# A change to a kernel

A Trainium2 kernel in Tile for eight cores. Each change is traced through the code before it is run; then its result is given, and at the end why.

## The inputs

From the reference program:

~~~python
D_MODEL = 1024
BATCH = 1
SEQ = 1024
DEPTH = 1
CHUNK = 64
N_META = 16
BLOCK = math.gcd(N_META, CHUNK)
N_MIXERS = 2
N_LAYERS_A = (DEPTH + N_MIXERS - 1) // N_MIXERS
N_LAYERS_B = DEPTH // N_MIXERS
EPS = 1e-6
D_FF = 2816
A_HEADS = 8
A_DK = D_MODEL // 2 // A_HEADS
A_DV = D_MODEL // A_HEADS
A_CONV = 4
A_QK = A_HEADS * A_DK
A_V = A_HEADS * A_DV
A_COLS = 2 * A_QK + 2 * A_V + 2 * A_HEADS
B_HEADS = 8
B_DK = 128
B_DV = D_MODEL // B_HEADS
B_F = B_HEADS * B_DK
B_I = B_HEADS * B_DV
B_COLS = 2 * B_F + 2 * B_I
kernel_name = 'hybrid_mlstm_hgrn2_macaron_trunk'
_drawn_inputs = setup_float32
def setup_float32(seed: int = 0) -> dict:
    key = jax.random.key(0)
    ks = jax.random.split(key, 16)
    f32 = jnp.float32
    x = jax.random.normal(ks[0], (BATCH, SEQ, D_MODEL), f32)
    meta_tokens = jax.random.normal(ks[1], (N_META, D_MODEL), f32)
    norm_gains = 1.0 + 0.1 * jax.random.normal(ks[2], (DEPTH, 6, D_MODEL), f32)
    ffn_w_in = jax.random.normal(ks[3], (DEPTH, 2, D_MODEL, 2 * D_FF), f32) * D_MODEL ** -0.5
    ffn_w_out = jax.random.normal(ks[4], (DEPTH, 2, D_FF, D_MODEL), f32) * D_FF ** -0.5
    a_w_in = jax.random.normal(ks[5], (N_LAYERS_A, D_MODEL, A_COLS), f32) * D_MODEL ** -0.5
    a_conv_w = jax.random.normal(ks[6], (N_LAYERS_A, A_CONV, 2 * A_QK), f32) * A_CONV ** -0.5
    a_conv_b = 0.01 * jax.random.normal(ks[7], (N_LAYERS_A, 2 * A_QK), f32)
    i_bias = 0.1 * jax.random.normal(ks[8], (N_LAYERS_A, A_HEADS), f32)
    f_bias_a = jnp.linspace(3.0, 6.0, A_HEADS, dtype=f32)[None, :] + 0.1 * jax.random.normal(ks[9], (N_LAYERS_A, A_HEADS), f32)
    a_gate_b = jnp.concatenate([i_bias, f_bias_a], axis=-1)
    a_w_out = jax.random.normal(ks[10], (N_LAYERS_A, A_V, D_MODEL), f32) * A_V ** -0.5
    b_w_in = jax.random.normal(ks[11], (N_LAYERS_B, D_MODEL, B_COLS), f32) * D_MODEL ** -0.5
    b_f_bias = 0.1 * jax.random.normal(ks[12], (N_LAYERS_B, B_F), f32)
    b_lb_raw = 0.5 * jax.random.normal(ks[13], (DEPTH, B_F), f32)
    b_g_norm = 1.0 + 0.1 * jax.random.normal(ks[14], (N_LAYERS_B, B_I), f32)
    b_w_out = jax.random.normal(ks[15], (N_LAYERS_B, B_I, D_MODEL), f32) * B_I ** -0.5
    return {'x': x, 'meta_tokens': meta_tokens, 'norm_gains': norm_gains, 'ffn_w_in': ffn_w_in,
            'ffn_w_out': ffn_w_out, 'a_w_in': a_w_in, 'a_conv_w': a_conv_w, 'a_conv_b': a_conv_b,
            'a_gate_b': a_gate_b, 'a_w_out': a_w_out, 'b_w_in': b_w_in, 'b_f_bias': b_f_bias,
            'b_lb_raw': b_lb_raw, 'b_g_norm': b_g_norm, 'b_w_out': b_w_out}
def setup_float32(seed=0):
    import zlib
    import numpy as np
    out = dict(_drawn_inputs(seed))
    spreads = {}
    factors = {'a_conv_b': 3.946}
    for name, (base, spread) in spreads.items():
        noise = np.random.default_rng([zlib.crc32(name.encode()), seed]).standard_normal(out[name].shape)
        drawn = base * np.exp(spread * noise) if base else spread * noise
        out[name] = __import__('jax').numpy.asarray(drawn.astype(out[name].dtype))
    for name, factor in factors.items():
        out[name] = (out[name] * factor).astype(out[name].dtype)
    return out
def setup_inputs():
    return {k: jnp.asarray(v).astype(jnp.bfloat16) for k, v in setup_float32(0).items()}
~~~

## The kernel

This version passes the check below. Parts that the changes do not touch are left out, as marked.

~~~python
import contextlib
import math
from concourse import mybir
import concourse.bass as bass
from concourse.libnrt import ArmIdentity
from concourse.replica_groups import get_dma_mask_from_physical
BF = mybir.dt.bfloat16
F32 = mybir.dt.float32
AF = mybir.ActivationFunctionType
ALU = mybir.AluOpType
ET = mybir.EngineType
GROUPS = [list(range(8))]
D = 1024
EPS = 1e-6
KSCALE = 8.0
NEG = -1.0e30
def core_at(arm, logical):
    return next(a.pa for a in (ArmIdentity(k, n=512) for k in range(512))
                if a.logical == logical and a.node_id_4 == arm.node_id_4)
def target(arm):
    return core_at(arm, arm.logical - arm.logical % 8)
def input_shard_spec():
    return {}
def bc(ap, axis, n):
    v = ap.unsqueeze(axis)
    shape = list(v.shape)
    shape[axis] = n
    return v.to_broadcast(shape)
def kernel(tc, ins, outs):
# ... lines 30 to 33 left out
    MT = [128, 128, 96]
    stack = contextlib.ExitStack()
    with stack:
# ... lines 37 to 41 left out
        def bank(name):
            return pp.tile([128, 512], F32, name=name, tag="bank")
# ... lines 44 to 46 left out
        ident = cp.tile([128, 128], BF, name="ident")
        identf = cp.tile([128, 128], F32, name="identf")
        ones_d = cp.tile([128, 128], BF, name="ones_d")
        ones_2d = cp.tile([128, 128], BF, name="ones_2d")
        onesf = cp.tile([128, 128], F32, name="onesf")
        eps = cp.tile([128, 1], F32, name="eps")
        mhalf = cp.tile([128, 1], F32, name="mhalf")
        tiny = cp.tile([128, 1], F32, name="tiny")
        logk = cp.tile([128, 1], F32, name="logk")
        nc.scalar.preload_act_table_set("silu_and_others")
        nc.vector.memset(ones_d[:], 1.0 / D)
        nc.vector.memset(identf[:], 1.0)
        nc.gpsimd.affine_select(identf[:], identf[:], [[-1, 128]], ALU.is_equal, 0.0, base=0, channel_multiplier=1)
        nc.vector.memset(eps[:], EPS)
        nc.vector.memset(mhalf[:], -0.5)
# ... lines 62 to 66 left out
        NR = [8, 8, 6]
        recv = [actp.tile([128, NR[m], 130], BF, name=f"recv{m}") for m in range(3)]
        zr = actp.tile([8, 2, 130], F32, name="zr")
        zq = actp.tile([128, 8, 130], BF, name="zq")
        vr = actp.tile([128, 8, 130], BF, name="vr")
        yr = actp.tile([128, 8, 128], BF, name="yr")
# ... lines 73 to 75 left out
        def exchange(i, dst, src, pattern="R p S f -> S p R f"):
            inc = cc.remote_dma_broadcast_einops(dst, src, remote_sem=cc.sems[i], rearrange=pattern)
            cc.wait_inc(cc.sems[i], inc, acquire=[dst])
        def warm(n):
            w = bank("warm")
            for _ in range(n):
                nc.tensor.matmul(w[:, 0:128], lhsT=ones_d[:], rhs=ones_d[:], start=True, stop=True, skip_group_check=True)
# ... lines 83 to 85 left out
        win0 = sp_.tile([128, 8, 2, 352], BF, name="win0")
        def xtile(name, n=128):
            return sp_.tile([128, 1024], BF, name=name, tag="xt", bufs=8)
        xt = [xtile("x0"), xtile("x1")]
        BL = [(0, 2), (2, 5), (5, 8)]
        BN = [128 * (b - a) + (16 if b == 8 else 0) for a, b in BL]
        u1T = [sp_.tile([128, 8, n], BF, name=f"u1T{i}") for i, n in enumerate(BN)]
# ... lines 93 to 96 left out
        graw = sp_.tile([48, 128], BF, name="graw")
# ... lines 98 to 110 left out
        cw = cp.tile([5, 128], BF, name="cw")
        gb = cp.tile([8, 2], BF, name="gb")
        small = [(xom[0:2], meta[bass.ds(pid * 2, 2), :])]
        for g in range(2):
            small.append((gb[:, g:g + 1], ins["a_gate_b"][0, bass.ds(pid + 8 * g, 1)].partition_broadcast(8)))
        for half in range(2):
            sl = bass.ds(pid * 64 + 512 * half, 64)
            small.append((cw[0:4, 64 * half:64 * half + 64], ins["a_conv_w"][0, :, sl]))
            small.append((cw[4:5, 64 * half:64 * half + 64], ins["a_conv_b"][0:1, sl]))
        wgr = cp.tile([128, 8, 16], BF, name="wgr")
        aw = ins["a_w_in"][0].rearrange("(k p) f -> p k f", p=128)
        nc.sync.dma_start(out=wgr[:], in_=aw[:, :, 3072:3088])
        NW = 23
        last, gate = [], []
        def wload(dst, src):
            i = nc.sync.dma_start(out=dst, in_=src)
            last.append(i)
            if gate:
                tc.add_manual_dep(
                    i.ins, gate.pop().ins.name,
                    mybir.DependencyInfo(mybir.DependencyClass.Sync, mybir.DependencyReason.DATA), reason="gate")
            depth = 3 if 40 < len(last) < 73 else 5
            if len(last) > depth:
                tc.add_manual_dep(
                    i.ins, last[-1 - depth].ins.name,
                    mybir.DependencyInfo(mybir.DependencyClass.Sync, mybir.DependencyReason.DATA), reason="depth")
        def unit(name):
            return wp.tile([128, 2048], BF, name=name, tag="W", bufs=NW)
# ... lines 139 to 155 left out
        for c in range(12):
            w = unit(f"ain{c}")[:].rearrange("p (k f) -> p k f", k=8)
            ain.append(w)
            for hf in range(2):
                wload(w[:, 4 * hf:4 * hf + 4], aw[:, 4 * hf:4 * hf + 4, 256 * c:256 * c + 256])
        g5 = cp.tile([128, 1024], BF, name="g5")
# ... lines 162 to 164 left out
        for q in range(4):
            w = unit(f"aout{q}")[:].rearrange("p (k d) -> p k d", k=2)
            aout.append(w)
            for j in range(2):
                wload(w[:, j], aov[:, 2 * q + j])
# ... lines 170 to 172 left out
        def load_win2(p):
            us = []
            for q in range(2):
                w = unit(f"wi2_{p}_{q}")[:].rearrange("p (k h f) -> p k h f", k=4, h=2)
                us.append(w)
                for h in range(2):
                    wload(w[:, :, h], src2[:, 4 * q:4 * q + 4, h, 256 * p:256 * p + 256])
            win2.append(us)
        def load_wout2(p):
            w = unit(f"wo2_{p}")[:].rearrange("p (f d) -> p f d", f=2)
            wout2.append(w)
            for j in range(2):
                wload(w[:, j], src3[:, 2 * p + j])
# ... lines 186 to 189 left out
        gT = cp.tile([128, 6, 8], F32, name="gT")
        g1h = cp.tile([128, 8], F32, name="g1h")
# ... lines 192 to 194 left out
        def gains():
            nc.vector.tensor_copy(gT[:].rearrange("p a b -> p (a b)"), gpsb[:, 0:48])
            nc.vector.tensor_scalar(g1h[:], gT[:, 1], 0.5, None, ALU.mult)
            nc.vector.tensor_scalar(gT[:, 0], gT[:, 0], math.sqrt(D), None, ALU.mult)
        def norm_a(src, n, split=0):
            ss = work.tile([128, 2], F32, name="ss", bufs=9)
            rs = work.tile([128, 1], F32, name="rs", bufs=9)
            if split:
                sq = work.tile([128, 1024], BF, name="sq", bufs=1)
                nc.scalar.activation(sq[:n, 0:split], src[:, 0:split], AF.Square, accum_out=ss[:n, 0:1])
            if split < 1024:
                sqd = work.tile([128, 1024], BF, name="sqd", tag="xs", bufs=3)
                nc.vector.scalar_tensor_tensor(sqd[:n, split:1024], src[:, split:1024], 1.0, src[:, split:1024],
                                               ALU.mult, ALU.mult, accum_out=ss[:n, 1:2])
            if 0 < split < 1024:
                nc.gpsimd.tensor_scalar(rs[:n], ss[:n, 0:1], ss[:n, 1:2], D * EPS, ALU.add, ALU.add)
            else:
                c = 1 if split == 0 else 0
                nc.gpsimd.tensor_scalar(rs[:n], ss[:n, c:c + 1], D * EPS, None, ALU.add)
            nc.gpsimd.tensor_tensor(rs[:n], rs[:n], mhalf[:n], ALU.pow)
            return rs
        xs, tps = {}, {}
        def scale(t, src, n):
            xs[t] = work.tile([128, 1024], BF, name="xs", tag="xs", bufs=3)
            if t == "m":
                nc.scalar.activation(xs[t][:n], src, AF.Copy, scale=rs[t][:n])
            else:
                nc.vector.tensor_scalar(xs[t][:n], src, rs[t][:n], None, ALU.mult)
        def trans(t, n):
            tp = bank("tp")
            tps[t] = tp[:].bitcast(BF).rearrange("p (k t) -> p k t", k=8)
            for k in range(8):
                nc.tensor.transpose(tps[t][:, k, 0:n], xs[t][:n, 128 * k:128 * k + 128], ident[:n, :n])
        def blk(t):
            return 0 if t < 2 else (1 if t < 5 else 2)
        def evac(t, k0=0, k1=8):
            if t == "m":
                nc.vector.tensor_copy(u1T[2][:, :, 384:400], tps[t][:, :, 0:16])
            else:
                b = blk(t)
                c = 128 * (t - BL[b][0])
                nc.vector.tensor_copy(u1T[b][:, k0:k1, c:c + 128], tps[t][:, k0:k1])
        def sc(t):
            scale(t, xt[t][:], 128)
        def tr(t):
            trans(t, 128)
        def fold(k):
            nc.vector.tensor_scalar(win0[:, k], win0[:, k], gT[:, 0, k:k + 1], None, ALU.mult)
        acts = [actp.tile([128, 8, 130], BF, name=f"act{m}", tag=f"act{m}") for m in range(3)]
        def piece_mm(m, b, pg, pu, k):
            M = MT[m]
            for h, ps in ((0, pg), (1, pu)):
                nc.tensor.matmul(ps[:M, 0:BN[b]], lhsT=win0[:, k, h, 128 * m:128 * m + M], rhs=u1T[b][:, k],
                                 start=(k == 0), stop=(k == 7))
        def piece_ev(m, b, pg, pu):
            s0, s1 = BL[b]
            n = 128 * (s1 - s0)
            M = MT[m]
            sg = work.tile([128, 512], BF, name="sg", bufs=3)
# ... lines 254 to 263 left out
        def b0_mm(k):
            for m in range(3):
                piece_mm(m, 0, *b0[m], k)
        def norm_t(t):
            rs[t] = norm_a(xt[t][:], 128, 1024)
# ... lines 269 to 329 left out
        xoT = cp.tile([128, 8, 130], BF, name="xoT")
# ... lines 331 to 340 left out
        def prep_res(n):
            rg = work.tile([128, 8, 130], BF, name="rg", tag="rg", bufs=1)
            rsq = work.tile([128, 8, 130], BF, name="rsq", tag="rsq", bufs=1)
            return rg, rsq
        def res_sum(rsq, n):
            sp = bank("sa")
            for d in range(8):
                nc.tensor.matmul(sp[:, 0:n], lhsT=ones_d[:], rhs=rsq[:, d, 0:n], start=(d == 0), stop=(d == 7))
            A = work.tile([128, 130], F32, name="A", tag="A", bufs=2)
            return A, lambda: nc.vector.tensor_scalar(A[:, 0:n], sp[:, 0:n], EPS, None, ALU.add)
        YG = [(0, 2), (2, 4), (4, 6), (6, 7), (7, 8)]
        DY = [(j, d - a) for j, (a, b) in enumerate(YG) for d in range(a, b)]
        def post_norm(mm, ybanks, gy, gu, res, rg, A, n, name):
            ysq = work.tile([128, 8, 130], BF, name="ysq", bufs=1)
            yg = work.tile([128, 8, 130], BF, name="yg", bufs=1)
            yx = work.tile([128, 8, 130], BF, name="yx", bufs=1)
            ygq = work.tile([128, 8, 130], BF, name="ygq", bufs=1)
            ygg = work.tile([128, 8, 130], BF, name="ygg", bufs=1)
            sp = bank("sums")
            sq = bank("sumq")
            def sumq(j):
                for d in range(*YG[j]):
                    nc.tensor.matmul(sq[:, 0:n], lhsT=ones_d[:], rhs=ysq[:, d, 0:n],
                                     start=(d == 0), stop=(d == 7), skip_group_check=True)
            def sums(j):
                for i, (st, src) in enumerate(((ones_2d, yx), (ones_d, ygq))):
                    for d in range(*YG[j]):
                        nc.tensor.matmul(sp[:, n * i:n * i + n], lhsT=st[:], rhs=src[:, d, 0:n],
                                         start=(d == 0 and i == 0), stop=(d == 7), skip_group_check=True)
            t = work.tile([128, 8, 130], BF, name="tt", bufs=1)
            ln = work.tile([128, 130], F32, name="ln")
            w = work.tile([128, 130], BF, name="w")
            r = work.tile([128, 130], BF, name="r")
            tq = work.tile([128, 130], F32, name="tq")
            last = len(YG) - 1
            def sl(j):
                return slice(*YG[j])
            def first(j):
                d0, d1 = YG[j]
                v = ybanks[j][:, 0:(d1 - d0) * n].rearrange("p (d t) -> p d t", t=n)
                nc.scalar.activation(ysq[:, sl(j), 0:n], v, AF.Square)
                nc.vector.tensor_tensor(yg[:, sl(j), 0:n], v, bc(gy[:, sl(j)], 2, n), ALU.mult)
            def second(j):
                if j == last:
                    nc.vector.tensor_tensor(ygq[:, sl(j), 0:n], yg[:, sl(j), 0:n], yg[:, sl(j), 0:n], ALU.mult)
                else:
                    nc.scalar.activation(ygq[:, sl(j), 0:n], yg[:, sl(j), 0:n], AF.Square)
                nc.vector.tensor_tensor(yx[:, sl(j), 0:n], yg[:, sl(j), 0:n], res[:, sl(j)], ALU.mult)
                nc.gpsimd.tensor_tensor(ygg[:, sl(j), 0:n], yg[:, sl(j), 0:n], bc(gu[:, sl(j)], 2, n), ALU.mult)
            for j in range(last + 1):
                mm(j)
# ... lines 392 to 406 left out
            nc.vector.scalar_tensor_tensor(tq[:, 0:n], sq[:, 0:n], EPS, A[:, 0:n], ALU.add, ALU.mult)
            def tmul(eng, d0, d1):
                eng.tensor_tensor(t[:, d0:d1, 0:n], rg[:, d0:d1, 0:n], bc(w[:, 0:n], 1, d1 - d0), ALU.mult)
            def tadd(eng, d0, d1):
                eng.tensor_tensor(t[:, d0:d1, 0:n], t[:, d0:d1, 0:n], ygg[:, d0:d1, 0:n], ALU.add)
            s2 = work.tile([128, 130], F32, name="s2")
            tmul(nc.gpsimd, 6, 8)
            tadd(nc.gpsimd, 6, 8)
            tmul(nc.vector, 0, 2)
            tmul(nc.vector, 2, 4)
# ... lines 417 to 424 left out
            ln2 = work.tile([128, 130], F32, name="ln2")
            rho = cp.tile([128, n], BF, name="rho" + name)
# ... lines 427 to 429 left out
            rr = work.tile([128, 130], F32, name="rr")
            nc.scalar.activation(rr[:, 0:n], ln[:, 0:n], AF.Exp, scale=-1.0)
            h = cp.tile([128, 8, n], BF, name="h" + name)
            def h_fn():
                nc.vector.tensor_tensor(h[:], yg[:, :, 0:n], bc(r[:, 0:n], 1, 8), ALU.mult)
                nc.vector.tensor_tensor(h[:], h[:], res, ALU.add)
                A = work.tile([128, 130], F32, name="A", tag="A", bufs=2)
                nc.vector.tensor_tensor(A[:, 0:n], s2[:, 0:n], rr[:, 0:n], ALU.mult)
                return h, A
# ... lines 439 to 441 left out
        mx = mstack.enter_context(tc.sbuf_pool(name="mx", bufs=1, reuse_waits="tile"))
        cmask = mx.tile([128, 128], BF, name="cmask")
        nc.gpsimd.memset(cmask[:], 0.0)
        nc.gpsimd.affine_select(cmask[:], cmask[:], [[1, 128]], ALU.is_ge, -NEG, base=0, channel_multiplier=-1)
        sup8 = mx.tile([8, 8], F32, name="sup8")
        nc.gpsimd.memset(sup8[:], 1.0)
        nc.gpsimd.affine_select(sup8[:], sup8[:], [[1, 8]], ALU.is_gt, 0.0, base=0, channel_multiplier=-1)
        sel8 = mx.tile([8, 8, 128], BF, name="sel8")
        nc.vector.tensor_copy(sel8[:], bc(identf[0:8, 0:8], 2, 128))
        gbf = mx.tile([8, 2], F32, name="gbf")
        nc.vector.tensor_copy(gbf[:], gb[:])
        zero8 = mx.tile([128, 130], F32, name="zero8")
# ... lines 454 to 457 left out
        cwc = mx.tile([128, 5], F32, name="cwc")
        nc.vector.tensor_copy(cwc[:], cwpb[:, 0:5])
        cdiag = mx.tile([128, 4, 128], BF, name="cdiag")
        for j in range(4):
            nc.vector.tensor_scalar(cdiag[:, j], ident[:], cwc[:, j:j + 1], None, ALU.mult)
        v1 = mx.tile([128, 8, 129], BF, name="v1")
        vm = mx.tile([16, 129], BF, name="vm")
        nc.gpsimd.memset(v1[:, :, 128:129], 1.0)
        nc.gpsimd.memset(vm[:, 128:129], 1.0)
        z = mx.tile([128, 3 + 16 + 1024], BF, name="z")
        nc.vector.memset(z[:, 0:3], 0.0)
        yb = [bank(f"yb{j}") for j in range(len(YG))]
        def out1_mm(m, r, d):
            nc.tensor.matmul(
                yb[DY[d][0]][:, 130 * DY[d][1]:130 * DY[d][1] + 130],
                lhsT=wout1[m][r // 2][:, r % 2, 128 * d:128 * d + 128], rhs=recv[m][:, r],
                start=(m == 0 and r == 0 and DY[d][1] == 0), stop=(m == 2 and r == NR[2] - 1), skip_group_check=True)
# ... lines 475 to 484 left out
        wg = cp.tile([128, 8, 16], BF, name="wg")
        nc.vector.tensor_copy(wg[:].rearrange("p k (h g) -> p k h g", g=2), wgr[:].rearrange("p k (g h) -> p k h g", g=2))
        def out1_last(j):
            for r in range(NR[2]):
                for d in range(*YG[j]):
                    out1_mm(2, r, d)
        h1_fn, t1, rho1 = post_norm(out1_last, yb, g1h, gT[:, 2], xoT[:], rg, A1, 130, "1")
        u2 = cp.tile([128, 8, 130], BF, name="u2")
        zg = mx.tile([16, 130], F32, name="zg")
        def gates():
            zg_ps = bank("zg")
            for k in range(8):
                nc.tensor.matmul(zg_ps[0:16, 0:130], lhsT=wg[:, k], rhs=t1[:, k], start=(k == 0), stop=(k == 7))
            nc.vector.tensor_tensor(zg[:], zg_ps[0:16, 0:130], rho1[0:16], ALU.mult)
            exchange(3, zr[:], zg[:], "R (S g) f -> S R g f")
        def proj(dst_ps, c0, j, n, u=u2):
            for k in range(8):
                nc.tensor.matmul(dst_ps, lhsT=ain[c0 + j // 2][:, k, 128 * (j % 2):128 * (j % 2) + 128],
                                 rhs=u[:, k, 0:n], start=(k == 0 and j % 2 == 0), stop=(k == 7), skip_group_check=True)
        gi = mx.tile([8, 130], F32, name="gi")
        gf = mx.tile([8, 130], F32, name="gf")
        ga = mx.tile([8, 130], F32, name="ga")
        lf = mx.tile([8, 130], F32, name="lf")
        bl = mx.tile([8, 130], F32, name="bl")
        al = mx.tile([8, 130], F32, name="al")
        cl = mx.tile([8, 130], F32, name="cl")
        ap = mx.tile([8, 130], F32, name="ap")
        mb = mx.tile([8, 128], F32, name="mb")
        off = mx.tile([8, 2], F32, name="off")
        cx = mx.tile([8, 2], F32, name="cx")
        am = mx.tile([8, 8, 2], F32, name="am")
        dg = mx.tile([8, 2, 8], F32, name="dg")
        Es = mx.tile([128, 16], F32, name="Es")
        Ej = mx.tile([8, 8], F32, name="Ej")
        Ec = mx.tile([8, 1], F32, name="Ec")
        Mr = mx.tile([8, 128], BF, name="Mr")
        Gr = mx.tile([8, 128], BF, name="Gr")
        col = mx.tile([128, 8], F32, name="col")
        amc = mx.tile([16, 1], F32, name="amc")
        ws = mx.tile([128, 8], F32, name="ws")
        wsm = mx.tile([16, 1], F32, name="wsm")
        dec = mx.tile([128, 8], F32, name="dec")
        Gc = mx.tile([128, 8], BF, name="Gc")
        emm = mx.tile([128, 8], F32, name="emm")
        W = mx.tile([128, 8, 128], BF, name="W")
        G = mx.tile([64, 8, 128], BF, name="G")
        id8 = identf[0:8, 0:8]
        E = Es[:, 7:16]
        def copy(eng, dst, src):
            if eng is nc.scalar:
                nc.scalar.activation(dst, src, AF.Copy)
            else:
                eng.tensor_copy(dst, src)
        zs = actp.tile([128, 8, 130], BF, name="zs", tag="act0")
        def qk_mm(b, u):
            ps = bank("qk")
            def mm(k):
                for jj in range(2):
                    j = 2 * b + jj
                    nc.tensor.matmul(ps[:, 130 * jj:130 * jj + 130], lhsT=ain[j // 2][:, k, 128 * (j % 2):128 * (j % 2) + 128],
                                     rhs=u[:, k], start=(k == 0 and jj == 0), stop=(k == 7), skip_group_check=True)
            return ps, mm
        def qk_all(b, u):
            ps, mm = qk_mm(b, u)
            for k in range(8):
                mm(k)
            return ps
        def qk_ev(b, ps, scaled):
            po = 64 * (b // 2)
            h0 = 4 * (b % 2)
            for odd in range(2):
                hs = slice(64 * odd, 64 * odd + 64)
                src = ps[hs, 0:260].rearrange("p (j t) -> p j t", t=130)
                dst = zs[po:po + 64, h0 + odd:h0 + odd + 3:2]
                if scaled:
                    nc.vector.tensor_tensor(dst, src, bc(rho1[hs], 1, 2), ALU.mult)
                else:
                    copy(nc.scalar, dst, src)
        qraw = mx.tile([128, 260], BF, name="qraw")
        def qk_ev_pool(b, ps):
            nc.scalar.activation(qraw[:], ps[:, 0:260], AF.Copy)
            po = 64 * (b // 2)
            h0 = 4 * (b % 2)
            for odd in range(2):
                hs = slice(64 * odd, 64 * odd + 64)
                nc.gpsimd.tensor_tensor(zs[po:po + 64, h0 + odd:h0 + odd + 3:2], qraw[hs].rearrange("p (j t) -> p j t", t=130),
                                        bc(rho1[hs], 1, 2), ALU.mult)
        vs = actp.tile([128, 8, 130], BF, name="vs", tag="act1")
        def v_part(b, eng):
            ps = bank("vp")
            for jj in range(2):
                proj(ps[:, 130 * jj:130 * jj + 130], 4, 2 * b + jj, 130)
            copy(eng, vs[:, 2 * b:2 * b + 2], ps[:, 0:260].rearrange("p (j t) -> p j t", t=130))
        qk0, qk0_mm = qk_mm(0, t1)
        qk1, qk1_mm = qk_mm(1, t1)
        for k in range(4):
            qk0_mm(k)
        for k in range(2):
            qk1_mm(k)
        gates()
        for k in range(4, 8):
            qk0_mm(k)
        for k in range(2, 8):
            qk1_mm(k)
        for d, eng in ((0, nc.vector), (2, nc.vector), (4, nc.gpsimd), (6, nc.gpsimd)):
            eng.tensor_tensor(u2[:, d:d + 2], t1[:, d:d + 2, 0:130], bc(rho1[:], 1, 2), ALU.mult)
        qk2 = qk_all(2, t1)
        qk_ev(0, qk0, True)
        nc.vector.tensor_scalar(gf[:], zr[:, 1], gbf[:, 1:2], None, ALU.add)
        nc.vector.scalar_tensor_tensor(ga[:], gf[:], -1.0, gf[:], ALU.mult, ALU.min)
        nc.scalar.activation(ga[:], ga[:], AF.Exp)
        nc.scalar.activation(ga[:], ga[:], AF.Ln, bias=onesf[0:8, 0:1])
        nc.vector.tensor_scalar(gi[:], zr[:, 0], gbf[:, 0:1], None, ALU.add)
        qk_ev(1, qk1, True)
        nc.vector.scalar_tensor_tensor(lf[:], gf[:], 0.0, ga[:], ALU.min, ALU.subtract)
        nc.vector.tensor_tensor_scan(bl[:, 0:128], lf[:, 0:128], zero8[0:8, 0:128], 0.0, ALU.add, ALU.add)
        nc.vector.tensor_tensor_scan(bl[:, 128:130], lf[:, 128:130], zero8[0:8, 128:130], 0.0, ALU.add, ALU.add)
        qk_ev_pool(2, qk2)
        nc.vector.tensor_tensor(al[:], gi[:], bl[:], ALU.subtract)
        nc.vector.tensor_tensor_scan(cl[:, 2:130], al[:, 0:128], al[:, 0:128], NEG, ALU.max, ALU.max)
        nc.vector.tensor_tensor_scan(cl[:, 0:2], al[:, 128:130], al[:, 128:130], NEG, ALU.max, ALU.max)
        qk_ev(3, qk_all(3, u2), False)
        exchange(4, zq[:], zs[:])
        v_part(0, nc.scalar)
        offp = bank("offp")
        nc.tensor.matmul(offp[0:8, 1:2], lhsT=sup8[:], rhs=bl[:, 127:128], start=True, stop=False, skip_group_check=True)
        nc.tensor.matmul(offp[0:8, 1:2], lhsT=onesf[0:8, 0:8], rhs=bl[:, 129:130], start=False, stop=True, skip_group_check=True)
        nc.tensor.matmul(offp[0:8, 0:1], lhsT=sup8[:], rhs=bl[:, 129:130], start=False, stop=True, skip_group_check=True)
        nc.vector.tensor_copy(off[:], offp[0:8, 0:2])
        nc.vector.tensor_tensor(cx[:], cl[:, 1:130:128], off[:], ALU.subtract)
        nc.vector.tensor_tensor(dg[:], bc(id8, 1, 2), bc(cx[:], 2, 8), ALU.mult)
        nc.vector.tensor_scalar(ap[:, 0:128], al[:, 0:128], off[:, 1:2], None, ALU.subtract)
        nc.vector.tensor_scalar(ap[:, 128:130], al[:, 128:130], off[:, 0:1], None, ALU.subtract)
        nc.vector.tensor_tensor(am[:], bc(ap[:, 128:130], 1, 8), bc(id8, 2, 2), ALU.mult)
        v_part(1, nc.scalar)
        ep = bank("ep")
        nc.tensor.matmul(ep[:, 0:16], lhsT=onesf[0:8, :], rhs=dg[:].rearrange("p a b -> p (a b)"), start=True, stop=True, skip_group_check=True)
        nc.vector.tensor_tensor_scan(Es[:], ep[:, 0:16], zero8[:, 0:16], 0.0, ALU.max, ALU.max)
        nc.vector.scalar_tensor_tensor(Ej[:], E[0:8, 0:8], 1.0, id8, ALU.mult, ALU.mult, accum_out=Ec[:])
        nc.vector.tensor_scalar(Mr[:], cl[:, 2:130], off[:, 1:2], Ec[:], ALU.subtract, ALU.max)
        nc.vector.scalar_tensor_tensor(mb[:], bl[:, 0:128], off[:, 1:2], Mr[:], ALU.add, ALU.add)
        nc.scalar.activation(Gr[:], Mr[:], AF.Exp, scale=-1.0, bias=Ec[:])
        v_part(2, nc.scalar)
        colp = bank("colp")
        nc.tensor.transpose(colp[:, 0:8], ap[:, 0:128], identf[0:8, 0:8])
        nc.tensor.transpose(colp[:, 8:16], mb[:], identf[0:8, 0:8])
        nc.tensor.transpose(colp[:].bitcast(BF)[:, 128:136], Gr[:], ident[0:8, 0:8])
        nc.tensor.matmul(colp[0:16, 32:33], lhsT=am[:].rearrange("p a b -> p (a b)"), rhs=onesf[0:8, 0:1], start=True, stop=True, skip_group_check=True)
        nc.vector.tensor_copy(col[:], colp[:, 0:8])
        nc.vector.tensor_copy(amc[:], colp[0:16, 32:33])
        nc.vector.tensor_copy(Gc[:], colp[:].bitcast(BF)[:, 128:136])
        nc.vector.tensor_tensor(ws[:], col[:], E[:, 1:9], ALU.subtract)
        nc.vector.tensor_tensor(wsm[:], amc[:], E[0:16, 0:1], ALU.subtract)
        nc.vector.tensor_tensor(dec[:], E[:, 0:8], E[:, 1:9], ALU.subtract)
        nc.scalar.activation(emm[:], colp[:, 8:16], AF.Exp, scale=-1.0, bias=logk[:])
        nc.scalar.activation(ws[:], ws[:], AF.Exp)
        nc.scalar.activation(wsm[:], wsm[:], AF.Exp)
        nc.scalar.activation(dec[:], dec[:], AF.Exp)
        nc.scalar.preload_act_table_set("silu_and_others")
        nc.vector.tensor_copy(z[:, 3:19].rearrange("p (r j) -> p r j", j=2), zq[:, :, 128:130])
        for hf, eng in enumerate((nc.vector, nc.gpsimd)):
            eng.tensor_copy(z[:, 19 + 512 * hf:531 + 512 * hf].rearrange("p (r t) -> p r t", r=4), zq[:, 4 * hf:4 * hf + 4, 0:128])
        v_part(3, nc.vector)
        exchange(5, vr[:], vs[:])
        mps = []
        def w_mask(hf):
            mp = bank("mp")
            mps.append(mp)
            nc.tensor.matmul(mp[:], lhsT=ident[:], rhs=bc(cmask[:], 1, 4), start=True, stop=False, skip_group_check=True)
        def w_mm(hf):
            for c in range(4):
                nc.tensor.matmul(mps[hf][:, 128 * c:128 * c + 128], lhsT=sel8[:, 4 * hf + c], rhs=Mr[:],
                                 start=False, stop=True, skip_group_check=True)
        def w_exp(hf):
            for c in range(4):
                nc.scalar.activation(W[:, 4 * hf + c], mps[hf][:, 128 * c:128 * c + 128], AF.Exp, scale=-1.0,
                                     bias=col[:, 4 * hf + c:4 * hf + c + 1])
        qT = mx.tile([64, 8, 128], BF, name="qT")
        kT = mx.tile([64, 16 + 1024], BF, name="kT")
        qg = mx.tile([64, 8, 128], BF, name="qg")
        def conv(dst_ps, n, t0):
            for j in range(4):
                nc.tensor.matmul(dst_ps, lhsT=cdiag[:, j], rhs=z[:, t0 + j:t0 + j + n], start=(j == 0), stop=(j == 3))
        sgo = actp.tile([128, 8, 128], BF, name="sgo", tag="sgo")
        ogs = {}
        def og_half(j):
            b, jj = divmod(j, 2)
            if b not in ogs:
                ogs[b] = bank("og")
            proj(ogs[b][:, 128 * jj:128 * jj + 128], 8, j, 128)
        def og_ev(b):
            nc.scalar.activation(sgo[:, 2 * b:2 * b + 2].rearrange("p a t -> p (a t)"), ogs[b][:, 0:256], AF.Tanh, scale=0.5)
        cps = [bank("cps0"), bank("cps1")]
        cpm = bank("cpm")
        conv(cps[0][:], 512, 16)
        conv(cpm[:, 0:16], 16, 0)
        gp = bank("gp")[:].bitcast(BF)
        for c in range(8):
            nc.tensor.transpose(gp[0:64, 128 * c:128 * c + 128], Gc[:, c:c + 1].to_broadcast([128, 64]), ident[:])
        conv(cps[1][:], 512, 528)
        for hf in range(2):
            nc.scalar.activation(kT[:, 16 + 512 * hf:528 + 512 * hf], cps[hf][64:128], AF.Silu, bias=cwc[64:128, 4:5])
            if hf == 0:
                nc.scalar.activation(kT[:, 0:16], cpm[64:128, 0:16], AF.Silu, bias=cwc[64:128, 4:5])
            nc.scalar.activation(qT[:, 4 * hf:4 * hf + 4].rearrange("p c t -> p (c t)"), cps[hf][0:64], AF.Silu, bias=cwc[0:64, 4:5])
        nc.scalar.preload_act_table_set("exp_and_others")
        h1, A2 = h1_fn()
        rg = prep_res(128)[0]
        nc.gpsimd.tensor_tensor(rg[:, :, 0:128], h1[:, :, 0:128], bc(gT[:, 4], 2, 128), ALU.mult)
        nc.vector.tensor_copy(G[:].rearrange("p c t -> p (c t)"), gp[0:64, :])
        vmt = mx.tile([128, 16], BF, name="vmt")
        kw = mx.tile([128, 8, 64], BF, name="kw")
        kwm = mx.tile([16, 64], BF, name="kwm")
        PT = mx.tile([128, 8, 128], BF, name="PT")
        S = [mx.tile([64, 129], F32, name=f"S{c}") for c in range(8)]
        Sb = mx.tile([64, 8, 129], BF, name="Sb")
        ktps = [bank("ktp0")[:].bitcast(BF), bank("ktp1")[:].bitcast(BF)]
        vtp = bank("vtp")[:].bitcast(BF)
        mt = bank("mt")
        mtb = mt[:].bitcast(BF)
        dps = []
        ogs[0] = bank("og")
        sps = []
        def kt_part(hf):
            for c in range(4):
                i = 4 * hf + c
                nc.tensor.transpose(ktps[hf][:, 64 * c:64 * c + 64], kT[:, 16 + 128 * i:144 + 128 * i], ident[0:64, 0:64])
        def kw_part(hf):
            hs = slice(4 * hf, 4 * hf + 4)
            nc.vector.tensor_tensor(kw[:, hs], ktps[hf][:, 0:256].rearrange("p (c f) -> p c f", c=4), bc(ws[:, hs], 2, 64), ALU.mult)
        def vt_part(hf):
            for c in range(4 * hf, 4 * hf + 4):
                nc.tensor.transpose(vtp[:, 128 * c:128 * c + 128], vr[:, c, 0:128], ident[:])
        def v1_part(hf, eng):
            copy(eng, v1[:, 4 * hf:4 * hf + 4, 0:128], vtp[:, 512 * hf:512 * hf + 512].rearrange("p (c f) -> p c f", c=4))
        def score(hf):
            sp = bank("sp")
            for c in range(4 * hf, 4 * hf + 4):
                nc.tensor.matmul(sp[:, 128 * (c % 4):128 * (c % 4) + 128], lhsT=kT[:, 16 + 128 * c:144 + 128 * c], rhs=qT[:, c],
                                 start=(c % 4 == 0), stop=True, skip_group_check=True)
            return sp
        def pt_part(hf):
            hs = slice(4 * hf, 4 * hf + 4)
            nc.vector.tensor_tensor(PT[:, hs], sps[hf][:].rearrange("p (c t) -> p c t", c=4), W[:, hs], ALU.mult)
        def qg_part(hf):
            hs = slice(4 * hf, 4 * hf + 4)
            nc.gpsimd.tensor_tensor(qg[:, hs], qT[:, hs], G[:, hs], ALU.mult)
        def dview(c):
            if c in (-1, 6):
                o = 128 if c < 0 else 257
                return mt[0:64, o:o + 129]
            return dps[c // 3][0:64, 129 * (c % 3):129 * (c % 3) + 129]
        def delta(c):
            if c in (0, 3):
                dps.append(bank("dp"))
            lhsT, rhs = (kwm[:], vm[:]) if c < 0 else (kw[:, c], v1[:, c])
            nc.tensor.matmul(dview(c), lhsT=lhsT, rhs=rhs, start=(c in (-1, 0, 3)), stop=True, skip_group_check=True)
        def state(c):
            last = c == 7
            dst = Sb[:, c] if last else S[c][:]
            if c == 0:
                nc.vector.tensor_copy(dst, dview(-1))
            else:
                nc.vector.scalar_tensor_tensor(dst, S[c - 1][:], dec[0:64, c - 1:c], dview(c - 1), ALU.mult, ALU.add)
        def state_b(c):
            nc.scalar.activation(Sb[:, c], S[c][:], AF.Copy)
        qg_part(0)
        qg_part(1)
        kt_part(0)
        ktm = ktps[0][0:16, 256:320]
        nc.tensor.transpose(ktm, kT[:, 0:16], ident[0:64, 0:64])
        kw_part(0)
        nc.vector.tensor_scalar(kwm[:], ktm, wsm[:], None, ALU.mult)
        nc.vector.tensor_copy(vmt[:].rearrange("p (r j) -> p r j", j=2), vr[:, :, 128:130])
        vt_part(0)
        vt_part(1)
        w_mask(0)
        nc.tensor.transpose(mtb[0:16, 0:128], vmt[:], ident[:])
        kt_part(1)
        v1_part(0, nc.vector)
        nc.vector.tensor_copy(vm[:, 0:128], mtb[0:16, 0:128])
        kw_part(1)
        for c in range(-1, 3):
            delta(c)
        w_mm(0)
        state(0)
        v1_part(1, nc.vector)
        state_b(0)
        sps.append(score(0))
        sps.append(score(1))
        for c in range(3, 7):
            delta(c)
        w_mask(1)
        w_mm(1)
        og_half(0)
        og_half(1)
        w_exp(0)
        state(1)
        state(2)
        state_b(1)
        state_b(2)
        w_exp(1)
        state(3)
        pt_part(0)
        state(4)
        state(5)
        for c in range(3, 6):
            state_b(c)
        yT = actp.tile([128, 8, 128], BF, name="yT", tag="act0")
        ytok = mx.tile([128, 8, 128], BF, name="ytok")
        den = mx.tile([128, 8], F32, name="den")
        grp = [(0, 3), (3, 6), (6, 8)]
        ops = []
        def out_mm(*gs):
            for g in gs:
                op = bank("op")
                ops.append(op)
                for c in range(*grp[g]):
                    o = 129 * (c - grp[g][0])
                    nc.tensor.matmul(op[:, o:o + 129], lhsT=PT[:, c], rhs=v1[:, c],
                                     start=(o == 0), stop=False, skip_group_check=True)
            for g in gs:
                for c in range(*grp[g]):
                    o = 129 * (c - grp[g][0])
                    nc.tensor.matmul(ops[g][:, o:o + 129], lhsT=qg[:, c], rhs=Sb[:, c],
                                     start=False, stop=True, skip_group_check=True)
        def out_ev(g):
            c0, c1 = grp[g]
            n = c1 - c0
            ov = ops[g][:, 0:129 * n].rearrange("p (c f) -> p c f", f=129)
            dv = den[:, c0:c1]
            yield nc.vector.scalar_tensor_tensor(dv, ov[:, :, 128], -1.0, emm[:, c0:c1], ALU.mult, ALU.max)
            yield nc.vector.tensor_tensor(dv, dv, ov[:, :, 128], ALU.max)
            yield nc.vector.reciprocal(dv, dv)
            if g < 2:
                for c in range(c0, c1):
                    nc.scalar.activation(ytok[:, c], ov[:, c - c0, 0:128], AF.Copy, scale=den[:, c:c + 1])
                yield
            yield nc.vector.tensor_tensor(ytok[:, c0:c1], ov[:, :, 0:128], bc(dv, 2, 128), ALU.mult)
        yt_last = []
        def out_tp(g):
            c0, c1 = grp[g]
            ytpb = bank("ytp")[:].bitcast(BF).rearrange("p (c t) -> p c t", c=8)
            for c in range(c0, c1):
                nc.tensor.transpose(ytpb[:, c], ytok[:, c], ident[:])
            if g == 1:
                yt_last.append(nc.scalar.activation(yT[:, c0:c1], ytpb[:, c0:c1], AF.Copy))
            else:
                nc.vector.tensor_copy(yT[:, c0:c1], ytpb[:, c0:c1])
        out_mm(0)
        og_half(2)
        ev0, ev1, ev2 = out_ev(0), out_ev(1), out_ev(2)
        state(6)
        state_b(6)
        pt_part(1)
        next(ev0)
        state(7)
        next(ev0)
        next(ev0)
        next(ev0)
        out_mm(1, 2)
        for _ in range(4):
            next(ev1)
            next(ev2)
        og_ev(0)
        og_half(3)
        out_tp(0)
        og_half(4)
        out_tp(2)
        out_tp(1)
        exchange(6, yr[:], yT[:])
        gate.extend([yt_last[-1]] * 2)
        load_wout2(2)
        for p in range(3, 11):
            load_win2(p)
            load_wout2(p)
        og_ev(1)
        og_half(5)
        og_ev(2)
        og_half(6)
        og_half(7)
        og_ev(3)
        def sig(b):
            bs = slice(2 * b, 2 * b + 2)
            nc.vector.tensor_scalar(sgo[:, bs], sgo[:, bs], 0.5, 0.5, ALU.mult, ALU.add)
        sig(0)
        sig(1)
        sig(2)
        sig(3)
        mstack.close()
        fx = stack.enter_context(tc.sbuf_pool(name="fx", bufs=1, reuse_waits="tile"))
        nc.scalar.preload_act_table_set("natural_log_exp_and_others")
        yo = actp.tile([128, 8, 128], BF, name="yo", tag="act1")
        for k in range(8):
            nc.vector.tensor_tensor(yo[:, k], yr[:, k], sgo[:, k], ALU.mult)
        ob = [bank(f"ob{j}") for j in range(len(YG))]
        def out_proj(j):
            for k in range(8):
                for d in range(*YG[j]):
                    o = 128 * DY[d][1]
                    nc.tensor.matmul(ob[j][:, o:o + 128], lhsT=aout[k // 2][:, k % 2, 128 * d:128 * d + 128],
                                     rhs=yo[:, k], start=(k == 0 and o == 0), stop=(k == 7), skip_group_check=True)
        h2_fn, t3, rho3 = post_norm(out_proj, ob, gT[:, 3], gT[:, 4], h1[:, :, 0:128], rg, A2, 128, "2")
        nc.scalar.preload_act_table_set("silu_and_others")
        h2, _ = h2_fn()
        act2 = fx.tile([128, 22, 128], BF, name="act2")
        y2 = [bank("y2a"), bank("y2b"), bank("y2c")]
        YC = [slice(0, 512), slice(512, 768), slice(768, 1024)]
        def in2(p):
            pg, pu = bank("pg2"), bank("pu2")
            for k in range(8):
                for f in range(2):
                    for h, ps in ((0, pg), (1, pu)):
                        nc.tensor.matmul(ps[:, 128 * f:128 * f + 128], lhsT=win2[p][k // 4][:, k % 4, h, 128 * f:128 * f + 128],
                                         rhs=t3[:, k, 0:128], start=(k == 0 and f == 0), stop=(k == 7), skip_group_check=True)
            gr = work.tile([128, 2, 128], BF, name="gr")
            ur = work.tile([128, 2, 128], BF, name="ur")
            rho = bc(rho3[:], 1, 2)
            nc.vector.tensor_tensor(gr[:], pg[:, 0:256].rearrange("p (f t) -> p f t", f=2), rho, ALU.mult)
            nc.vector.tensor_tensor(ur[:], pu[:, 0:256].rearrange("p (f t) -> p f t", f=2), rho, ALU.mult)
            nc.scalar.activation(gr[:], gr[:], AF.Silu)
            nc.vector.tensor_tensor(act2[:, 2 * p:2 * p + 2], gr[:], ur[:], ALU.mult)
        def out2(p, banks=range(3)):
            for b in banks:
                for f in range(2):
                    nc.tensor.matmul(y2[b][:, 0:YC[b].stop - YC[b].start], lhsT=act2[:, 2 * p + f], rhs=wout2[p][:, f, YC[b]],
                                     start=(p == 0 and f == 0), stop=(p == 10 and f == 1))
        h2t = fx.tile([128, 1024], BF, name="h2t")
        fa = [fx.tile([128, 1024], BF, name=f"fa{r}") for r in range(7)]
        for f in fa:
            nc.gpsimd.memset(f[:], 0.0)
        stack_cc.close()
        cc2 = stack.enter_context(tc.collective(replica_groups=GROUPS, shared_outs=[f[:] for f in fa], sems=14))
        nc.vector.tensor_scalar(g5[:], g5[:], 0.5, None, ALU.mult)
        for p in range(11):
            in2(p)
            if p == 2:
                h2p = bank("h2p")
                h2pb = h2p[:].bitcast(BF)
                for k in range(8):
                    nc.tensor.transpose(h2pb[:, 128 * k:128 * k + 128], h2[:, k], ident[:])
                nc.vector.tensor_copy(h2t[:], h2pb)
            if p >= 2:
                out2(p - 2)
        nc.scalar.preload_act_table_set("natural_log_exp_and_others")
        for b in range(3):
            out2(9, (b,))
            out2(10, (b,))
        ss2 = fx.tile([128, 3], F32, name="ss2")
        rs2 = fx.tile([128, 1], F32, name="rs2")
        fin = fx.tile([128, 1024], BF, name="fin")
        y5 = fx.tile([128, 1024], BF, name="y5")
        def fin_sq(b):
            n = YC[b].stop - YC[b].start
            sq = work.tile([128, 1024], BF, name="sq", bufs=1)
            nc.scalar.activation(sq[:, 0:n], y2[b][:, 0:n], AF.Square, accum_out=ss2[:, b:b + 1])
        def fin_y5(b):
            nc.vector.tensor_tensor(y5[:, YC[b]], y2[b][:, 0:YC[b].stop - YC[b].start], g5[:, YC[b]], ALU.mult)
        fin_sq(0)
        fin_y5(0)
        fin_sq(1)
        fin_y5(1)
        fin_sq(2)
        nc.vector.reduce_sum(rs2[:], ss2[:], axis=mybir.AxisListType.X)
        nc.scalar.activation(rs2[:], rs2[:], AF.Ln, scale=1.0 / D, bias=eps[:])
        nc.scalar.activation(rs2[:], rs2[:], AF.Exp, scale=-0.5)
        fin_y5(2)
        sl = [slice(0, 640), slice(640, 1024)]
        nc.vector.tensor_scalar(fin[:, sl[0]], y5[:, sl[0]], rs2[:], None, ALU.mult)
        nc.scalar.activation(fin[:, sl[1]], y5[:, sl[1]], AF.Copy, scale=rs2[:])
        for hf in range(2):
            nc.vector.tensor_tensor(fin[:, sl[hf]], fin[:, sl[hf]], h2t[:, sl[hf]], ALU.add)
        ranks = range(1, 8)
        for arm in tc.SwitchCoreId([ET.Pool]):
            rank = arm.logical % 8
            if rank:
                to = target(arm)
                for i in range(2):
                    cc2.remote_dma(fa[rank - 1][:, sl[i]], fin[:, sl[i]], remote_sem=cc2.sems[7 * i + rank - 1], pid=to.pnc,
                                   routing_id=to.rid, dma_engine_mask=get_dma_mask_from_physical(arm.pa.phys, to.phys))
            else:
                cc2.wait_entry_barrier(synchronizes=[f[:] for f in fa])
                for i in range(2):
                    for r in ranks:
                        mask = get_dma_mask_from_physical(core_at(arm, arm.logical + r).phys, arm.pa.phys)
                        cc2.wait_inc(cc2.sems[7 * i + r - 1], mask.bit_count(), acquire=[fa[r - 1][:, sl[i]]])
        for i in range(2):
            nc.sync.dma_start(out=out[0:128, sl[i]], in_=fin[:, sl[i]])
        for i in range(2):
            for r in ranks:
                (nc.scalar if r % 2 else nc.sync).dma_start(out=out[128 * r:128 * r + 128, sl[i]], in_=fa[r - 1][:, sl[i]])
        manual.close()
~~~

## The check

Each version is built for the chip and then run in the instruction-level simulator with its race detector on. The run must end, and the outputs must be finite and agree with the reference within bounds. A version can fail by a data race, a semaphore race, a deadlock, NaN or inf, wrong values, a read of memory that it has not written, or a refusal by the build. The simulator fills memory that was never written with NaN and refuses most reads of bytes that still belong to an earlier tile. Tile gives a tile its slot at its first write; tiles of one tag take their slots in the order in which the code first writes them, while other ready work may be reordered; a deadlock over slots is found when the kernel is built.

## Change 1, to the kernel above

~~~diff
--- before.py
+++ after.py
@@ -723,9 +723,13 @@
                 nc.tensor.matmul(sp[:, 128 * (c % 4):128 * (c % 4) + 128], lhsT=kT[:, 16 + 128 * c:144 + 128 * c], rhs=qT[:, c],
                                  start=(c % 4 == 0), stop=True, skip_group_check=True)
             return sp
-        def pt_part(hf):
-            hs = slice(4 * hf, 4 * hf + 4)
-            nc.vector.tensor_tensor(PT[:, hs], sps[hf][:].rearrange("p (c t) -> p c t", c=4), W[:, hs], ALU.mult)
+        spb = mx.tile([128, 4, 128], BF, name="spb")
+        def pt_part0():
+            nc.scalar.activation(spb[:].rearrange("p c t -> p (c t)"), sps[0][:], AF.Copy)
+            nc.gpsimd.tensor_tensor(PT[:, 0:4], spb[:], W[:, 0:4], ALU.mult)
+        def pt_part1(c):
+            nc.vector.tensor_tensor(PT[:, c:c + 2], sps[1][:, 128 * (c - 4):128 * (c - 2)].rearrange("p (c t) -> p c t", c=2),
+                                    W[:, c:c + 2], ALU.mult)
         def qg_part(hf):
             hs = slice(4 * hf, 4 * hf + 4)
             nc.gpsimd.tensor_tensor(qg[:, hs], qT[:, hs], G[:, hs], ALU.mult)
@@ -746,8 +750,8 @@
                 nc.vector.tensor_copy(dst, dview(-1))
             else:
                 nc.vector.scalar_tensor_tensor(dst, S[c - 1][:], dec[0:64, c - 1:c], dview(c - 1), ALU.mult, ALU.add)
-        def state_b(c):
-            nc.scalar.activation(Sb[:, c], S[c][:], AF.Copy)
+        def state_b(c, eng=nc.scalar):
+            copy(eng, Sb[:, c], S[c][:])
         qg_part(0)
         qg_part(1)
         kt_part(0)
@@ -769,27 +773,28 @@
         w_mm(0)
         state(0)
         v1_part(1, nc.vector)
-        state_b(0)
+        state_b(0, nc.gpsimd)
         sps.append(score(0))
-        sps.append(score(1))
         for c in range(3, 7):
             delta(c)
         w_mask(1)
         w_mm(1)
+        sps.append(score(1))
         og_half(0)
         og_half(1)
         w_exp(0)
         state(1)
         state(2)
-        state_b(1)
-        state_b(2)
+        state_b(1, nc.gpsimd)
+        state_b(2, nc.gpsimd)
+        pt_part0()
         w_exp(1)
         state(3)
-        pt_part(0)
         state(4)
         state(5)
-        for c in range(3, 6):
+        for c in range(3, 7):
             state_b(c)
+        state(6)
         yT = actp.tile([128, 8, 128], BF, name="yT", tag="act0")
         ytok = mx.tile([128, 8, 128], BF, name="ytok")
         den = mx.tile([128, 8], F32, name="den")
@@ -832,13 +837,11 @@
             else:
                 nc.vector.tensor_copy(yT[:, c0:c1], ytpb[:, c0:c1])
         out_mm(0)
-        og_half(2)
         ev0, ev1, ev2 = out_ev(0), out_ev(1), out_ev(2)
-        state(6)
-        state_b(6)
-        pt_part(1)
+        state(7)
+        pt_part1(4)
+        pt_part1(6)
         next(ev0)
-        state(7)
         next(ev0)
         next(ev0)
         next(ev0)
@@ -847,6 +850,7 @@
             next(ev1)
             next(ev2)
         og_ev(0)
+        og_half(2)
         og_half(3)
         out_tp(0)
         og_half(4)
~~~

### Trace

1. Hunks in order.
 - Hunk 1: `pt_part(hf)` goes. New tile `spb` in `mx`, [128, 4, 128] BF, 1024 bytes per partition. `pt_part0` copies `sps[0]` on ScalarE and multiplies by `W[:, 0:4]` on GpSimd into `PT[:, 0:4]`. `pt_part1(c)` multiplies two chunks of `sps[1]` by `W` on VectorE.
 - Hunk 2: `state_b(c, eng=nc.scalar)` goes through `copy`.
 - Hunk 3: `state_b(0)`, `(1)`, `(2)` go to GpSimd; `score(1)` moves behind `w_mm(1)`; `pt_part0()` sits before `w_exp(1)`; `pt_part(0)` goes; the `state_b` loop becomes `range(3, 7)`; `state(6)` follows it.
 - Hunk 4: `og_half(2)`, `state(6)`, `state_b(6)` and `pt_part(1)` leave the place after `out_mm(0)`; `state(7)`, `pt_part1(4)` and `pt_part1(6)` come there, before the first `next(ev0)`.
 - Hunk 5: `og_half(2)` comes back after `og_ev(0)`.

2. `pt_part0`: who writes `spb` before its read? `nc.scalar.activation(spb[:]..., sps[0][:], AF.Copy)` fills all 4 x 128 columns from a 512-column bank, which `score(0)` wrote in four matmuls. The bank is fp32 in PSUM and ScalarE may read it. The multiply on GpSimd then has `spb`, `W` and `PT`, all SBUF. The Trainium skill's PSUM page bars GpSimd from PSUM, and no operand here is in PSUM. `W[:, 0:4]` comes from `w_exp(0)`, which stands earlier in the code. Tile carries ScalarE to GpSimd as a dependency on `spb`, so this place is sound.

3. `pt_part1`: for c = 4 the slice is `128 * 0:128 * 2`, columns 0 to 255; for c = 6 it is 256 to 511. `score(1)` puts chunk c at `128 * (c % 4)`: chunk 4 at 0, 5 at 128, 6 at 256, 7 at 384. The halves match `PT[:, 4:6]` and `PT[:, 6:8]`, and the shapes are [128, 2, 128] on both sides. One PSUM input on VectorE is legal. `W[:, 4:8]` is written by `w_exp(1)` earlier. Index 1 of `sps` still is `score(1)`, since the two appends keep their order.

4. `out_mm(0)` takes c = 0, 1, 2: it reads `PT[:, 0:3]` (from `pt_part0`) and `Sb[:, 0:3]` (from the GpSimd `state_b` calls). `copy(nc.gpsimd, ...)` becomes `tensor_copy` from `S[c]`, F32 in SBUF, to `Sb`, BF in SBUF. `state(0)` precedes `state_b(0, nc.gpsimd)`; `state(1)` and `state(2)` precede `state_b(1)` and `state_b(2)`. Every producer of these three comes first.

5. The loop with the new bound, by hand. Before it run `state(3)`, `state(4)`, `state(5)`. `state(c)` has `dst = Sb[:, c] if last else S[c][:]`, so these write S[3], S[4], S[5].
 - c = 3: `copy(nc.scalar, Sb[:, 3], S[3][:])`; S[3] is written.
 - c = 4 and c = 5: S[4] and S[5] are written.
 - c = 6: `nc.scalar.activation(Sb[:, 6], S[6][:], AF.Copy)`. Who writes S[6]? Only `state(6)`, through `nc.vector.scalar_tensor_tensor(dst, S[5][:], dec[0:64, 5:6], dview(5), ...)`. That call is the line after the loop.
 The read therefore stands ahead of the only write in program order. In the earlier code the two lines were `state(6)` then `state_b(6)`.

6. Could anything else fill S[6], or reorder the two? `S = [mx.tile([64, 129], F32, name=f"S{c}") for c in range(8)]` gives each chunk its own tile with its own name, and no memset of S is printed. Tile builds dependencies from the access history in the order traced, so `state(6)` after the read is a write-after-read: the scheduler must keep the write behind the read rather than in front of it. Reordering of ready work cannot repair it. Since a tile gets its slot at the first write, S[6] has no written contents when ScalarE reads 129 columns of 64 partitions.

7. What follows from it? If the read were let through, `Sb[:, 6]` would hold unwritten bytes (NaN in the simulator, or what an earlier tile left there), and `out_mm(1, 2)` feeds `Sb[:, c]` for c = 6 through `qg[:, 6]` into `ops[2]`. `state(7)` reads S[6] itself, after `state(6)`, and is correct. The illegal read is met before any output is touched.

8. Remaining places: banks. First writes now run `dp`, `sp0`, `dp` (second), `mp1`, `sp1`, `og0`, `op0`, `op1`, `op2`, then `og1`. Does anything that frees a bank wait for a later first write? `mp0` and `mp1` end with `w_exp`, `sp0` with `pt_part0`, the dp banks with `state(3)` and `state(6)`, `sp1` with `pt_part1(6)`, `mt` with `state(7)`. All of these stand before `out_mm(1, 2)`, and `og0` is freed by `og_ev(0)` before `og_half(2)`. When `op2` is first written, `og0`, `op0`, `op1` and `op2` are the ones still to be read. The pool's bank count is in left-out lines, but no cycle shows here.

9. `og_half(2)`: j = 2 gives b = 1, jj = 0, so `ogs[1]` is created and `start` holds at j % 2 == 0; `og_half(3)` then adds columns 128 to 255 of the same bank. `og_ev(1)` still comes after both. The move closes by this order.

10. Weighing: `spb`, the split of PT, the engine moves and the bank order hold. The c = 6 trip of `for c in range(3, 7)` reads S[6] ahead of its only writer on every schedule, as the traced order fixes it. The forecast is a read of memory that was never written. NaN downstream is its later effect; a refusal by the build for the same read is a lesser possibility, as the builder's treatment of a tile without a write is not printed.

Verdict before the run: it reads memory that it has not written, or goes out of bounds (chance of passing: 3 in 100).

### Result

The version read memory that it had not written, or went out of bounds.

~~~text
concourse.bass_interp.WorkerFailure: Worker process crashed during simulation: 1 (exit code 1), 2 (exit code 1), 3 (exit code 1), 4 (exit code 1), 5 (exit code 1), 6 (exit code 1), 7 (exit code 1), 8 (exit code 1)
Worker 1 raised RuntimeError: Attempt to read data for sbuf tensor S6_1385 (id: 207) accessed memory that's potentially conflicting with
- u1T1_171 (line 92, id: 26)
(The other workers' errors are in this exception's `raised`, and on stderr.)
~~~

## Trying a fix

Step 5 found it: the message's S6_1385 is the S[6] that the c = 6 trip of `for c in range(3, 7)` reads before `state(6)`; unclaimed, its bytes still conflict with u1T1_171. Moving `state(6)` before the loop supplies the write and keeps the change's bound.

~~~diff
--- before.py
+++ after.py
@@ -793,7 +793,7 @@
         state(4)
         state(5)
+        state(6)
         for c in range(3, 7):
             state_b(c)
-        state(6)
         yT = actp.tile([128, 8, 128], BF, name="yT", tag="act0")
         ytok = mx.tile([128, 8, 128], BF, name="ytok")
~~~

`state(6)` needs S[5], `dec` and the second dp bank, all written earlier, so ScalarE then reads a filled S[6]. The failing version already got through the build, and the patch adds no tile or bank. By the printed order eight banks may be live at `og0`: `mt`, two mp, two dp, two sp and `og0`; the releases of the first seven wait for no bank later than `og0`. A second fault hidden behind the first in the later steps remains the main risk, a small one. Chance of passing: 92 in 100.

The patched version passed the check.

The pass confirms that writing S[6] before the loop's last trip clears the refusal; the patched version was not run on a chip. The patch cures the fault and gives up no part of the change: the copies for c = 3, 4 and 5 gain no dependency on `state(6)`. Returning to `range(3, 6)` with `state_b(6)` after `state(6)` would also mend it. The other hunks were tested only together.

## Why change 1 failed

The deciding rule, a slot at the first write and a refusal of bytes of an earlier tile, comes from the check's description. Before the change, `state(6)` stood directly in front of `state_b(6)`, so ScalarE's copy waited for VectorE's write. A chip would be harmed too (not run): the code gives `Sb[:, 6]` foreign bytes, and `out_mm(1, 2)` multiplies them with `qg[:, 6]` into `ops[2]`.

The trace in hindsight. The forecast was right. Step 5 decided it by running the loop to its last trip, and step 6 rightly excluded a rescue by reordering.

Step 8 has one false detail: it counts `op0` among the banks still to be read when `op2` is first written. The four `next(ev0)` calls stand before `out_mm(1, 2)`, and the fourth makes the last reads of `ops[0]` through the ScalarE copies into `ytok`, so only `og0`, `op1` and `op2` remain. The slip makes the bank count one too high and does not touch the verdict.

Step 8 left the number of banks open, because those lines are left out. The patched version passes with the same moves, so the bank order, `spb` and the GpSimd copies together hold in the simulator.

To carry over. When a loop bound grows to take in a call that stood after its producer, run the new last trip and check that the line writing its source tile still comes earlier in the code.
